# A change to a kernel

A Trainium2 kernel in raw Bass. Each change is traced through the code before it is run; then its result is given, and at the end why.

## The inputs

From the reference program:

~~~python
D_MODEL = 2048
BATCH = 1
SEQ = 256
DEPTH = 2
Q_BLOCK = 128
ROPE_THETA = 500000.0
ROPE_FRACTION_DENOM = 4
NORM_EPS = 1e-6
A_HEADS = 4
A_QK_DIM = 64
A_V_DIM = 128
B_HEADS = 4
B_HEAD_DIM = 128
IDX_HEADS = 8
IDX_DIM = 64
IDX_TOPK_MAX = 256
C_HEADS = 8
C_NOPE_DIM = 128
C_ROPE_DIM = 64
C_QK_DIM = C_NOPE_DIM + C_ROPE_DIM
C_V_DIM = 128
C_KV_RANK = 512
N_BRANCHES = 3
A_OUT = A_HEADS * A_V_DIM
B_OUT = B_HEADS * B_HEAD_DIM
C_OUT = C_HEADS * C_V_DIM
MIX_WIDTH = A_OUT + B_OUT + C_OUT
IN_WIDTHS = (
    A_HEADS * 2 * A_QK_DIM,
    A_HEADS * 2 * A_QK_DIM,
    A_OUT,
    B_HEADS * B_HEAD_DIM,
    B_HEAD_DIM,
    B_HEAD_DIM,
    IDX_HEADS * IDX_DIM,
    IDX_DIM,
    IDX_HEADS,
    C_HEADS * C_QK_DIM,
    C_KV_RANK,
    C_ROPE_DIM,
    N_BRANCHES * D_MODEL,
)
IN_WIDTH = sum(IN_WIDTHS)
D_FF = ((8 * D_MODEL + 3 * 256 - 1) // (3 * 256)) * 256
kernel_name = 'hybrid_gated_diff_dsa_mla_block'
_drawn_inputs = setup_inputs
def setup_inputs(seed: int = 0) -> dict:
    key = jax.random.key(seed)
    ks = jax.random.split(key, 20)
    def nrm(k, shape, scale):
        return jax.random.normal(k, shape, jnp.float32) * scale
    def gain(k, n):
        return 1.0 + 0.02 * jax.random.normal(k, (DEPTH, n), jnp.float32)
    return {
        'x': nrm(ks[0], (BATCH, SEQ, D_MODEL), 1.0),
        'attn_norm': gain(ks[1], D_MODEL),
        'w_in': nrm(ks[2], (DEPTH, D_MODEL, IN_WIDTH), D_MODEL ** -0.5),
        'a_q_norm': gain(ks[3], A_QK_DIM),
        'a_k_norm': gain(ks[4], A_QK_DIM),
        'a_lambda': nrm(ks[5], (DEPTH, 4, A_QK_DIM), 0.1),
        'a_sub_norm': gain(ks[6], A_V_DIM),
        'b_q_norm': gain(ks[7], B_HEAD_DIM),
        'b_k_norm': gain(ks[8], B_HEAD_DIM),
        'idx_k_norm': gain(ks[9], IDX_DIM),
        'c_q_norm': gain(ks[10], C_QK_DIM),
        'c_kv_norm': gain(ks[11], C_KV_RANK),
        'w_kv_b': nrm(ks[12], (DEPTH, C_KV_RANK, C_HEADS * (C_NOPE_DIM + C_V_DIM)), C_KV_RANK ** -0.5),
        'c_k_norm': gain(ks[13], C_QK_DIM),
        'w_branch': nrm(ks[14], (DEPTH, MIX_WIDTH, D_MODEL), MIX_WIDTH ** -0.5),
        'w_out': nrm(ks[15], (DEPTH, D_MODEL, D_MODEL), D_MODEL ** -0.5),
        'ffn_norm': gain(ks[16], D_MODEL),
        'w_gate_up': nrm(ks[17], (DEPTH, D_MODEL, 2 * D_FF), D_MODEL ** -0.5),
        'w_down': nrm(ks[18], (DEPTH, D_FF, D_MODEL), D_FF ** -0.5),
    }
def setup_inputs(seed=0):
    import zlib
    import numpy as np
    out = dict(_drawn_inputs(seed))
    spreads = {}
    factors = {'attn_norm': 3.419,
     'a_q_norm': 8.0,
     'a_k_norm': 8.0,
     'a_sub_norm': 7.711,
     'b_q_norm': 8.0,
     'b_k_norm': 8.0,
     'idx_k_norm': 6.831,
     'c_q_norm': 8.0,
     'c_kv_norm': 8.0,
     'c_k_norm': 8.0,
     'ffn_norm': 2.701}
    for name, (base, spread) in spreads.items():
        noise = np.random.default_rng([zlib.crc32(name.encode()), seed]).standard_normal(out[name].shape)
        drawn = base * np.exp(spread * noise) if base else spread * noise
        out[name] = __import__('jax').numpy.asarray(drawn.astype(out[name].dtype))
    for name, factor in factors.items():
        out[name] = (out[name] * factor).astype(out[name].dtype)
    return out
~~~

## The kernel

This version passes the check below. Parts that the changes do not touch are left out, as marked.

~~~python
import math
from contextlib import ExitStack, contextmanager
import numpy as np
import concourse.bass as bass
from concourse import mybir
from concourse.alu_op_type import AluOpType as ALU
F32 = mybir.dt.float32
F32R = mybir.dt.float32r
ACT = mybir.ActivationFunctionType
AX = mybir.AxisListType.X
ds = bass.ds
P = 128
SEQ, D, DEPTH = 256, 2048, 2
NT = SEQ // P
KT = D // P
A_HEADS, A_QK, A_V = 4, 64, 128
B_HEADS, B_DIM = 4, 128
I_HEADS, I_DIM = 8, 64
C_HEADS, C_NOPE, C_ROPE, C_V, C_RANK = 8, 128, 64, 128, 512
C_QK = C_NOPE + C_ROPE
# ... lines 21 to 24 left out
W_COLS = [2 * A_HEADS * A_QK, 2 * A_HEADS * A_QK, A_HEADS * A_V, B_HEADS * B_DIM, B_DIM, B_DIM,
          I_HEADS * I_DIM, I_DIM, I_HEADS, C_HEADS * C_QK, C_RANK, C_ROPE]
AQ, AK, AV, BQ, BK, BV, IQ, IK, IW, CQ, CKV, CKR, GATES = [sum(W_COLS[:n]) for n in range(len(W_COLS) + 1)]
N = 512
# ... lines 29 to 37 left out
B_KV = B_A + A_HEADS
B_C = B_KV + 1
B_BR = B_C + C_HEADS
# ... lines 41 to 44 left out
assert 0 < STUB <= N and C_HEADS + A_HEADS == NG and NF % 2 == 1
G_A, G_KV, G_C, ACT_GROUPS = B_A, B_A + A_HEADS, B_A + A_HEADS + NC, B_A + NG + NC
# ... lines 47 to 51 left out
MOVES = [(q, i) for q in range(4) for i in range(4)]
# ... lines 53 to 55 left out
ROT = {"a": A_QK // 4, "b": B_DIM // 4, "c": C_ROPE}
ROPE_AT = {"a": 0, "b": 2 * ROT["a"], "c": 2 * (ROT["a"] + ROT["b"])}
ROPE_W = 2 * sum(ROT.values())
GAINS = [("a_q_norm", A_QK), ("a_q_norm", A_QK), ("a_k_norm", A_QK), ("a_k_norm", A_QK), ("a_sub_norm", A_V),
         ("b_q_norm", B_DIM), ("b_k_norm", B_DIM), ("idx_k_norm", I_DIM), ("c_q_norm", C_QK), ("c_k_norm", C_QK)]
GA, _, _, _, GSUB, GBQ, GBK, GIK, GCQ, GCK, G_W = [sum(w for _, w in GAINS[:n]) for n in range(len(GAINS) + 1)]
# ... lines 62 to 70 left out
class Steps:
    def __init__(self, eng, sem, mark):
        self.eng, self.sem, self.mark, self.base, self.n = eng, sem, mark, 0, 0
    def hold(self):
        self.eng.sem_inc(self.mark, 1)
    def __call__(self, ins, wait=True):
        self.n += 1
        ins.then_inc(self.sem, 1)
        if wait:
            self.eng.wait_ge(self.sem, self.base + self.n)
    @contextmanager
    def turn(self, i, count, stride):
        base, n = self.base, self.n
        self.base, self.n = base + n + i * stride, 0
        yield
        assert 0 < self.n < stride, (self.n, stride)
        self.eng.sem_inc(self.sem, stride - self.n)
        self.base, self.n = base, n + count * stride
def hybrid_trunk(nc, x, attn_norm, w_in, a_q_norm, a_k_norm, a_lambda, a_sub_norm, b_q_norm, b_k_norm,
# ... lines 90 to 94 left out
    with ExitStack() as ctx:
        def sb(name, shape, dt=F32):
            return ctx.enter_context(nc.sbuf_tensor(name, shape, dt))
        def sem(name):
            return ctx.enter_context(nc.semaphore(name))
# ... lines 100 to 106 left out
        arena = sb("arena", [P, NT * (GATES + C_HEADS * (C_NOPE + C_V))])
        nat = sb("nat", [P, NT, N])
        tmp = sb("tmp", [P, 1024])
# ... lines 110 to 128 left out
        rsum = sb("rsum", [P, 2, NT])
        krot = sb("krot", [P, NT, C_ROPE])
        rck = sb("rck", [P, NT, C_HEADS])
        proj = arena[:, 0:NT * GATES].rearrange("p (t n) -> p t n", t=NT)
        kv = arena[:, NT * GATES:].rearrange("p (t h n) -> p t h n", t=NT, h=C_HEADS)
# ... lines 134 to 140 stand in the diff
            return small[:, a:a + n]
        qk_n = part(0, 512)
        iq_t, ik_t = part(1024, SEQ), part(1536, SEQ)
        bq_t = proj[:, :, BQ:BQ + 2 * SEQ]
        bq_turned = part(0, NT * N).rearrange("p (q k t s) -> p q k t s", q=4, k=4, t=NT)
        ik_rows = part(1792, NT * P).rearrange("p (t n) -> p t n", t=NT)
        rope_q = part(2048, 2 * NT * C_ROPE).rearrange("p (f t n) -> p f t n", f=2, t=NT)
        qr_all = proj[:, :, IQ:IQ + C_HEADS * C_ROPE]
        kr_all = proj[:, :, AK:AK + C_HEADS * C_ROPE]
        s_sb = part(2304, 2 * KEYS).rearrange("p (m n) -> p m n", m=2)
        c_nope = (part(0, 4 * SEQ).rearrange("p (a n) -> p a n", a=2), proj[:, :, AV:AV + 2 * SEQ])
        c_rope = ((part(1024, 2 * SEQ).rearrange("p (c n) -> p c n", c=2), part(1024, 4 * SEQ).rearrange("p (c n) -> p c n", c=2)),
# ... lines 153 to 159 stand in the diff
        turned, placed = part(2048, NT * N), part(1024, NT * N).rearrange("p (k s) -> p k s", k=4)
        ao_placed = arena[:, NT * GATES:NT * GATES + NT * N].rearrange("p (k s) -> p k s", k=4)
        spare = arena[:, NT * GATES:].rearrange("p (a n) -> p a n", n=NT * N)
        pre_turned, ak_turned = spare[:, 0], part(0, NT * N)
        ckv_placed, aq_t, ak_t = [spare[:, a].rearrange("p (k s) -> p k s", k=4) for a in (1, 2, 3)]
# ... lines 165 to 169 left out
        raw_landed = [sem(f"raw_landed{s}") for s in range(RING)]
        hi_ready, unit_done = sem("hi_ready"), sem("unit_done")
        lo_ready = sem("lo_ready")
        act_emptied, dve_emptied = sem("act_emptied"), sem("dve_emptied")
        attn_landed, const_landed, gains_landed = sem("attn_landed"), sem("const_landed"), sem("gains_landed")
        stored = [sem(f"stored{j}") for j in range(NC)]
        x_ready = [sem(f"x_ready{j}") for j in range(NC)]
        rope_landed = sem("rope_landed")
        half_t, half_hi, half_lo, gcol_out = sem("half_t"), sem("half_hi"), sem("half_lo"), sem("gcol_out")
        zeros_ready, top_rows, top_added = sem("zeros_ready"), sem("top_rows"), sem("top_added")
        pool_const, gcol_t, gains_free = sem("pool_const"), sem("gcol_t"), sem("gains_free")
        dve_step, dve_mark = sem("dve_step"), sem("dve_mark")
        var_ready, root_ready = sem("var_ready"), sem("root_ready")
        rx_ready, rs_ready = sem("rx_ready"), sem("rs_ready")
        gnow_ready = sem("gnow_ready")
        x_t, x_hi, x_lo = sem("x_t"), sem("x_hi"), sem("x_lo")
        m_rows, m_t, m_hi, m_lo = sem("m_rows"), sem("m_t"), sem("m_hi"), sem("m_lo")
        ckv_t, ckv_hi, ckv_lo = sem("ckv_t"), sem("ckv_hi"), sem("ckv_lo")
        ao_rows, ao_t, ao_hi, ao_lo = sem("ao_rows"), sem("ao_t"), sem("ao_hi"), sem("ao_lo")
        i_staged, i_t, i_sb, i_scored, i_relu, i_summed = (sem("i_staged"), sem("i_t"), sem("i_sb"),
                                                           sem("i_scored"), sem("i_relu"), sem("i_summed"))
        lam_dots, lam_exp = sem("lam_dots"), sem("lam_exp")
        head = {h: {n: sem(f"{h}_{n}") for n in ("staged", "qk_t", "qk_sb", "scored", "maxed", "exped", "p_ready",
                                                  "p_t", "p_sb", "o_done", "o_hi", "o_out")} for h in "abc"}
        gate_saved = sem("gate_saved")
        gate_back = [sem(f"gate_back{r}") for r in range(3)]
        gate_open = sem("gate_open")
        m_turned, m_placed = sem("m_turned"), sem("m_placed")
# ... lines 198 to 204 stand in the diff
        r_kv = rs[:, 72:74]
        block = ctx.enter_context(nc.Block())
        def units(l, blk):
            return l * (BLOCKS * UB) + blk * UB
        def lo_count(n, m):
            return n + (m + 1 + RING)
        def bank(pair, t=None, n=N):
            return acc[:, 2 * pair:2 * pair + 2, 0:n] if t is None else acc[:, 2 * pair + t, 0:n]
        @block.sync
        def _(sp):
# ... lines 215 to 226 left out
            def load_gain(l, i):
                at, (name, width) = sum(w for _, w in GAINS[:i]), GAINS[i]
                sp.dma_start(gains[:, at:at + width],
# ... lines 230 to 234 left out
            for l in range(DEPTH):
# ... lines 236 to 254 left out
                for c in range(0, A_HEADS):
# ... lines 256 to 260 left out
                for c in range(0, C_HEADS):
                    n = units(l, B_C) + c * UB
                    for m in range(UB):
                        unit(n, m, win, l, m, GATES + A_HEADS * N + c * N)
# ... lines 265 to 290 left out
        def _(pool):
# ... lines 292 to 301 left out
            def place(dst, blocks, moves=MOVES):
                dst = dst.rearrange("p k (t i s) -> p k t i s", t=NT, i=4)
                src = blocks.rearrange("p (k q t s) -> p k q t s", k=4, q=4, t=NT)
                for q, i in moves:
                    ins = pool.tensor_copy(dst[32 * q:32 * q + 32, :, :, i], src[32 * i:32 * i + 32, :, q])
                return ins
# ... lines 308 to 314 left out
            for l in range(DEPTH):
                pool.wait_ge(aq_rows, l + 1)
                place(aq_t, pre_turned).then_inc(a_placed, 1)
                pool.wait_ge(ckv_rows, l + 1)
                place(ckv_placed, pre_turned).then_inc(ckv_t, 1)
                pool.wait_ge(ak_rows, l + 1)
                place(ak_t, ak_turned).then_inc(a_placed, 1)
                for i in range(2):
                    probs_cols(head["a"], l * A_HEADS + i + 1, 0)
# ... lines 324 to 326 left out
                    for i in range(4):
                        ins = pool.tensor_copy(bq_cols[32 * q:32 * q + 32, :, :, i],
                                               bq_turned[32 * i:32 * i + 32, q].rearrange("p (a e) t s -> p a (e t) s", a=2))
                ins.then_inc(b_placed, 1)
# ... lines 331 to 360 stand in the diff
                    place(placed, turned, MOVES[:6] if j == NC - 1 else MOVES).then_inc(m_placed, 1)
                for j in range(NC):
                    pool.wait_ge(x_turned, l * NC + j + 1)
                    if j == 0:
# ... lines 365 to 367 left out
                    place(placed, turned, MOVES[:8] if j == NC - 1 else MOVES).then_inc(x_placed, 1)
                for j in range(NF):
                    pool.wait_ge(h_t, l * NF + j + 1)
                    place(hid_t[:, 4 * j:4 * j + 4], tmp[:, :]).then_inc(h_sb, 1)
        @block.tensor
        def _(pe):
            def unit(n, m, op, kt, pair, first, last, width=N):
                s = m % RING
                pe.wait_ge(hi_ready, n + (m + 1))
                for k in range(KU):
                    for t in range(NT):
                        for j in range(2):
                            pe.matmul(bank(pair, t, width), op[j][:, kt + k, t * P:(t + 1) * P], w_hi[:, s, k, 0:width],
                                      start=(first and k == 0 and j == 0), stop=False)
                pe.wait_ge(lo_ready, lo_count(n, m))
                for k in range(KU):
                    for t in range(NT):
                        mm = pe.matmul(bank(pair, t, width), op[0][:, kt + k, t * P:(t + 1) * P], w_lo[:, s, k, 0:width],
                                       start=False, stop=(last and k == KU - 1))
                mm.then_inc(unit_done, 1)
            def last_unit(n, m, op, kt, pair, width=N):
# ... lines 389 to 391 left out
                for t in range(NT):
                    for k in range(KU):
                        for j in range(2):
                            pe.matmul(bank(pair, t, width), op[j][:, kt + k, t * P:(t + 1) * P], w_hi[:, s, k, 0:width],
                                      start=False, stop=False)
                    for k in range(KU):
                        mm = pe.matmul(bank(pair, t, width), op[0][:, kt + k, t * P:(t + 1) * P], w_lo[:, s, k, 0:width],
                                       start=False, stop=(k == KU - 1))
                    mm.then_inc(unit_done if t else top_rows, 1)
            def whole(n, m0, op, pair, after, width=N, need=None):
                for m in range(UB):
                    if need:
                        need(m)
                    unit(n, m0 + m, op, KU * m, pair, m == 0, m == UB - 1, width)
                    if m in after:
                        after[m]()
            def rows_to_cols(b0, rows, tiles=4):
                for k in range(tiles):
                    for t in range(NT):
                        at = k * SEQ + t * P
                        mm = pe.transpose(acc[:, b0 + at // 512, at % 512:at % 512 + P],
# ... lines 413 to 442 left out
            def first_half(half):
                for k in (0, 1) if half == 0 else (2, 3):
                    for t in range(NT):
                        at = k * SEQ + t * P
                        mm = pe.transpose(acc[:, 4 + at // 512, at % 512:at % 512 + P], xs[:, t, k * P:(k + 1) * P], ident[:, :])
# ... lines 448 to 451 left out
            for l in range(DEPTH):
# ... lines 453 to 482 left out
                for i in range(PROJ2 // 2):
# ... lines 484 to 486 left out
                    for e in range(2):
                        pe.wait_ge(act_emptied, g + (e + 1))
                        def pair_t():
                            if h + e == l * PROJ2:
                                pe.wait_ge(i_staged, l + 1)
                                for t in range(NT):
                                    pe.transpose(acc[:, 4, SEQ + t * P:SEQ + (t + 1) * P], ik_rows[:, t], ident[:, :])
                                    pe.transpose(acc[:, 5, t * P:(t + 1) * P], proj[:, t, BK:BK + P], ident[:, :])
                            at = IQ + (i * 2 + e) * P
                            for t in range(NT):
                                mm = pe.transpose(acc[:, 4, t * P:(t + 1) * P], proj[:, t, at:at + P], ident[:, :])
# ... lines 498 to 506 left out
                A = head["a"]
                for i in range(A_HEADS // 2):
                    n = units(l, B_A + i * 2)
                    g = l * ACT_GROUPS + G_A + i * 2
                    h = l * A_HEADS + i * 2
                    for e in range(2):
                        pe.wait_ge(act_emptied, g + (e + 1))
                        def a_scores():
# ... lines 515 to 517 left out
                            for m in range(2):
                                r = slice(64 * m, 64 * m + 64)
                                scores(acc[:, 5 + m, 0:KEYS], [aq_t[r, i * 2 + e]], [ak_t[r, i * 2 + e]],
                                       A["scored"] if m else None)
                        def a_out(i):
                            pe.wait_ge(A["p_sb"], l * A_HEADS + i + 1)
                            pe.wait_ge(A["o_out"], l * A_HEADS + i + 1)
                            pt = p_t[:, 0]
                            v_rows = proj[:, :, AV + i * A_V:AV + (i + 1) * A_V]
# ... lines 527 to 532 left out
                for j in range(NC):
# ... lines 534 to 536 left out
                    if j == NC - 1:
                        pe.wait_ge(A["o_out"], (l + 1) * A_HEADS + 1)
                    for u in range(2):
                        unit(n, 2 * j + u, opb, KU * u, j % 2, u == 0, u == 1)
                        if (j, u) == (0, 1):
                            a_out(A_HEADS - 1)
                B, C = head["b"], head["c"]
                for i in range(C_HEADS // 2):
                    n = units(l, B_C + i * 2)
                    g = l * ACT_GROUPS + G_C + i * 2
                    h = l * C_HEADS + i * 2
                    hb = l * B_HEADS + i
                    for e in range(2):
# ... lines 550 to 556 stand in the diff
                                cq = CQ + hc * C_QK + C_ROPE
                                if e == 0:
                                    pe.transpose(acc[:, 5, t * P:(t + 1) * P], qr_all[:, t, i * P:(i + 1) * P], ident[:, :])
                                    pe.transpose(acc[:, 5, SEQ + t * P:SEQ + (t + 1) * P],
                                                 kr_all[:, t, i * P:(i + 1) * P], ident[:, :])
                                pe.transpose(acc[:, 4, t * P:(t + 1) * P], proj[:, t, cq:cq + C_NOPE], ident[:, :])
                                mm = pe.transpose(acc[:, 4, SEQ + t * P:SEQ + (t + 1) * P], kv[:, t, hc, 0:C_NOPE],
# ... lines 564 to 573 stand in the diff
                        def c_out(hc):
                            pe.wait_ge(C["p_sb"], l * C_HEADS + hc + 1)
                            pe.wait_ge(C["o_out"], l * C_HEADS + hc + 1)
                            out_t(4 if hc == C_HEADS - 1 else 7, kv[:, :, hc, C_NOPE:], p_t[:, 0], C["o_done"])
                        def b_scores():
                            pe.wait_ge(b_placed, l + 1)
                            pe.wait_ge(B["o_out"], hb + 1)
                            scores(acc[:, 5, 0:KEYS], [bq_t[:, i // 2, i % 2 * SEQ:(i % 2 + 1) * SEQ]], [bk_t[:, :]], B["scored"])
# ... lines 582 to 588 stand in the diff
                def branches(n, j, after):
                    for r, (pair, k0, us) in enumerate(((0, 4, (0, 1)), (3, 8, (2, 3, 4, 5)), (1, 0, (6, 7)))):
                        pe.wait_ge(dve_emptied, l * DVE_GROUPS + j * 3 + (r + 1))
                        if after is first_chunk:
                            if r == 0:
# ... lines 594 to 597 left out
                        for u in us:
                            if after is first_chunk and u < 2:
                                pe.wait_ge(B["o_out"], (l + 1) * B_HEADS + u)
                            if after is first_chunk and u in (2, 5):
                                pe.wait_ge(C["o_out"], (l + 1) * C_HEADS + (0 if u == 2 else 1))
                            unit(n, u, opb, k0 + KU * (u - us[0]), pair, u == us[0], u == us[-1])
                            if u in after:
                                after[u]()
                first_chunk = {1: lambda: c_out(C_HEADS - 1)}
# ... lines 607 to 654 left out
        def _(act):
# ... lines 656 to 697 left out
            for l in range(DEPTH):
# ... lines 699 to 732 left out
                def leave_proj(n, m, pair, col, width=N):
                    done(n, m)
                    act.wait_ge(rx_ready, l * 2 + 1)
                    for t in range(NT):
                        ins = copy(proj[:, t, ds(col, width)], bank(pair, t, width), rx[:, t:t + 1])
# ... lines 738 to 747 left out
                for i in range(PROJ2 // 2):
                    n, nq = bases(l, PROJ1 + i * 2)
                    h = l * PROJ2 + i * 2
                    for e in range(2):
# ... lines 752 to 761 left out
                        def leave(n):
                            leave_proj(n, e * UB + 7, e, (PROJ1 + PROJ2 - 1 - e - 2 * i) * N, N if i or e else STUB)
# ... lines 764 to 768 left out
                        through(n, nq, e * UB, {4: pair_sb, 6: pair_relu, 7: leave} |
# ... lines 770 to 788 left out
                A, B, C = head["a"], head["b"], head["c"]
                for i in range(A_HEADS // 2):
                    n, nq = bases(l, B_A + i * 2)
                    h = l * A_HEADS + i * 2
                    for e in range(2):
                        def a_o(i):
                            act.wait_ge(A["o_done"], l * A_HEADS + i + 1)
                            copy(proj[:, :, AQ + i * A_V:AQ + (i + 1) * A_V],
                                 acc[:, 7, 0:SEQ].rearrange("p (t n) -> p t n", t=NT)).then_inc(A["o_out"], 1)
                        def leave(n):
                            save_gate(n, e * UB + 7, e, l * ACT_GROUPS + i * 2 + (2 + G_A + e + 1),
                                      l * NG + i * 2 + e, l * (NG * 16) + i * 32 + (16 * e + 16))
                        through(n, nq, e * UB, {3: lambda n: exps(A, h + (e + 1), (0, 1)),
                                                7: leave} | ({1: lambda n: a_o(i * 2 + e - 1)} if i + e else {}))
# ... lines 803 to 807 left out
                through(n, nq, 0, {m: (lambda n, m=m: leave_kv(m)) for m in (1, 3, 5, 7)} |
                        {2: lambda n: a_o(A_HEADS - 1), 6: lambda n: root(l * ROOTS + 3, stats[:, 0:34], root_sb[:, 0:34])})
                def load_gate(r, piece, j):
                    act.dma_start(gates[:, ds(piece, 1)].rearrange("p k n -> p (k n)"),
                                  gate_store[ds(l * NG + BRANCH_ORDER[r] * NC + j, 1)].rearrange("a p n -> p (a n)"))\
                        .then_inc(gate_back[r], 16)
                for i in range(C_HEADS // 2):
                    n, nq = bases(l, B_C + i * 2)
                    h = l * C_HEADS + i * 2
# ... lines 817 to 823 stand in the diff
                                for m in range(2):
                                    r = slice(C_ROPE * m, C_ROPE * (m + 1))
                                    copy(c_rope[0][m][r, 1, 0:SEQ], acc[r, 5, 0:SEQ])
                                copy(c_rope[0][0][:, 0], acc[:, 5, SEQ:2 * SEQ])
                            copy(c_nope[0][:, :, e * SEQ:(e + 1) * SEQ], acc[:, 4, :].rearrange("p (a s) -> p a s", a=2))\
                                .then_inc(C["qk_sb"], 1)
                        def c_exps(n):
                            exps(C, h + (e + 1), (0,))
                        def b_exps(n):
                            exps(B, hb + 1, (1,))
                        def b_o(n):
                            act.wait_ge(B["o_done"], hb + 1)
                            copy(opb[0][:, ds(i + A_HEADS, 1), :].rearrange("p a s -> p (a s)"),
                                 acc[:, 5, 0:SEQ]).then_inc(B["o_hi"], 1)
                        def c_o(hc):
                            act.wait_ge(C["o_done"], l * C_HEADS + hc + 1)
                            copy(opb[0][:, A_HEADS + B_HEADS + hc], acc[:, 4 if hc == C_HEADS - 1 else 7, 0:SEQ])\
                                .then_inc(C["o_hi"], 1)
# ... lines 842 to 858 stand in the diff
                            after[3] = lambda n: root(l * ROOTS + 4, stats[:, 34:42], root_sb[:, 34:42])
                        through(n, nq, e * UB, after)
                def open_piece(r):
                    act.wait_ge(gate_back[r], l * (NC * 16) + 16)
                    g = gates[:, FIRST_PIECES[r]]
# ... lines 864 to 888 left out
                def all_saved(n):
                    c_o(C_HEADS - 1)
                    act.wait_ge(gate_saved, (l + 1) * (NG * 16) + 16)
                    open_piece(0)
                def ao_and_load(n):
                    act.wait_ge(ao_t, l + 1)
                    copy(opb[0][:, 0:4], ao_placed).then_inc(ao_hi, 1)
                    load_gate(0, 2, 1)
                def open_and_load_1(n):
                    open_piece(1)
                    load_gate(1, 3, 1)
                def open_and_load_2(n):
                    open_piece(2)
                    load_gate(2, 4, 1)
                n, nq = bases(l, B_BR)
                through(n, nq, 0, {1: all_saved, 2: ao_and_load, 4: open_and_load_1, 5: open_and_load_2})
                for j in range(1, NC - 1):
                    n, nq = bases(l, B_BR + j)
                    def open_and_load(n):
                        open_chunk(j)
                        load_gate(0, 4 * j + 2, j + 1)
                    through(n, nq, 0, {5: lambda n: merged_hi(j - 1), 2: open_and_load,
                                       4: lambda n: load_gate(1, 4 * j + 3, j + 1),
                                       6: lambda n: load_gate(2, 4 * j + 4, j + 1)})
# ... lines 913 to 961 left out
        def _(dve):
            step = Steps(dve, dve_step, dve_mark)
            def wait(s, v):
                dve.wait_ge(s, v)
# ... lines 966 to 971 left out
            def gain(at, d, h):
                return gains[:, at:at + d].unsqueeze(1).unsqueeze(1).to_broadcast([P, NT, h, d])
            def heads(ap, h):
                return ap.rearrange("p t (h d) -> p t h d", h=h)
            def turn(blocks, rows):
                return dve.transpose(blocks.rearrange("p (b t s) -> p t b s", b=N // 32, t=NT),
                                     rows.rearrange("p t (b s) -> p t b s", s=32))
            def squares(src, dst):
                h, d = src.shape[2], src.shape[3]
                v = tmp[:, 0:NT * h * d].rearrange("p (t h d) -> p t h d", t=NT, h=h)
                step(tt(v, src, src, ALU.mult))
                step(dve.tensor_reduce(dst, v, AX, ALU.add))
            def rope(X, h, rot, at):
                half = rot // 2
                ta = tmp[:, 0:NT * h * rot].rearrange("p (t h d) -> p t h d", t=NT, h=h)
                tb = tmp[:, 512:512 + NT * h * rot].rearrange("p (t h d) -> p t h d", t=NT, h=h)
                cc, ss = rope_sb[:, :, at:at + rot], rope_sb[:, :, at + rot:at + 2 * rot]
# ... lines 989 to 994 left out
            def reciprocal_roots(value, a, b, out, ready):
                v, r, y, z = stats[:, a:b], root_sb[:, a:b], tmp[:, 0:b - a], tmp[:, 64:64 + b - a]
# ... lines 997 to 1002 left out
            def chunk_squares(j):
                v = tmp[:, 0:NT * N].rearrange("p (t n) -> p t n", t=NT)
# ... lines 1005 to 1023 left out
            def softmax_in(S, value, b0, maps, scale, mask):
                m0, m1 = maps[0], maps[-1] + 1
                k = m1 - m0
                wait(S["scored"], value)
# ... lines 1028 to 1082 left out
            for l in range(DEPTH):
                A, B, C = head["a"], head["b"], head["c"]
# ... lines 1085 to 1131 left out
                def latent_tables():
                    half, at = C_ROPE // 2, ROPE_AT["c"]
# ... lines 1134 to 1136 left out
                    step(tt(rope_q[:, 0], cc, g(0, C_ROPE), ALU.mult), False)
                    step(tt(rope_q[:, 1, :, 0:half], ss[:, :, 0:half], g(half, half), ALU.mult), False)
                    step(tt(rope_q[:, 1, :, half:], ss[:, :, half:], g(0, half), ALU.mult), False)
                    nope = slice(GCK + C_ROPE, GCK + C_QK)
                    step(tt(gains[:, nope], gains[:, nope], gains[:, GCQ + C_ROPE:GCQ + C_QK], ALU.mult))
# ... lines 1142 to 1150 left out
                through(units(l, 2), 0, {0: [lambdas],
                                         1: [lambda: projected_squares(AK, proj[:, :, AQ:AK], 8, s_a[:, :, 0:8])]})
                through(units(l, 3), 0, {0: [latent_tables],
                                         1: [lambda: projected_squares(AV, proj[:, :, AK:AV], 8, s_a[:, :, 8:16])]})
                through(units(l, 4), 0, {})
                through(units(l, 5), 0, {
                    1: [lambda: projected_squares(BK, proj[:, :, BQ:BK], 4, stats[:, 34:42].rearrange("p (t h) -> p t h", t=NT)),
                        lambda: projected_squares(BV, proj[:, :, BK:BV], 1, stats[:, 42:44].rearrange("p (t h) -> p t h", t=NT))]})
                projected(PROJ1 - 1)
                squares(heads(proj[:, :, IK:IW], 1), stats[:, 32:34].rearrange("p (t h) -> p t h", t=NT))
# ... lines 1161 to 1169 left out
                def normed(X, h, d, r, g, rot, at):
                    step(tt(X, X, bc(r, d), ALU.mult))
                    step(tt(X, X, g, ALU.mult))
                    rope(X, h, rot, at)
                def index_rows():
                    normed(heads(proj[:, :, IK:IW], 1), 1, I_DIM, r_ik, gain(GIK, I_DIM, 1), ROT["a"], ROPE_AT["a"])
                    for m in range(2):
                        step(dve.tensor_copy(ik_rows[:, :, m * I_DIM:(m + 1) * I_DIM], proj[:, :, IK:IW]), False)
                    rope(heads(proj[:, :, IQ:IK], I_HEADS), I_HEADS, ROT["a"], ROPE_AT["a"])
                def index_weights():
                    step(dve.tensor_scalar(iws[:, :, :], proj[:, :, IW:IW + I_HEADS], I_HEADS ** -0.5 * I_DIM ** -0.5,
                                           None, ALU.mult), False)
                    step(dve.memset(score_i[:, :], 0.0))
                def norm_bk():
                    normed(heads(proj[:, :, BK:BV], 1), 1, B_DIM, r_bk, gain(GBK, B_DIM, 1), ROT["b"], ROPE_AT["b"])
                kr = krot[:, :, :].unsqueeze(2)
                def latent_squares():
                    projected(PROJ1 + 1)
                    squares(heads(proj[:, :, CKV:CKR], 1), stats[:, 24:26].rearrange("p (t h) -> p t h", t=NT))
                    squares(heads(proj[:, :, CKR:GATES], 1), stats[:, 42:44].rearrange("p (t h) -> p t h", t=NT))
                def shared_k():
                    projected(PROJ1)
                    step(tt(kr, heads(proj[:, :, CKR:GATES], 1), gain(GCK, C_ROPE, 1), ALU.mult))
                    rope(kr, 1, C_ROPE, ROPE_AT["c"])
                for i in range(PROJ2):
                    n = units(l, PROJ1 + i)
                    def norm_a():
                        a4 = heads(proj[:, :, ds(AQ + i * (4 * A_QK), 4 * A_QK)], 4)
                        g4 = gains[:, ds(GA + i * A_QK, A_QK)].unsqueeze(1).unsqueeze(1).to_broadcast([P, NT, 4, A_QK])
                        normed(a4, 4, A_QK, r_a[:, :, ds(i * 4, 4)], g4, ROT["a"], ROPE_AT["a"])
                    def norm_b():
                        b1 = heads(proj[:, :, ds(BQ + i * B_DIM, B_DIM)], 1)
# ... lines 1202 to 1213 left out
                    def turn_ckv():
                        wait(a_placed, l * 2 + 1)
                        turn(pre_turned, proj[:, :, CKV:CKR]).then_inc(ckv_rows, 1)
# ... lines 1217 to 1229 left out
                    if i == 1:
                        after[4] = [lambda: turn(pre_turned, proj[:, :, AQ:AK]).then_inc(aq_rows, 1)]
                    if i == PROJ2 - 1:
                        after[3].insert(0, lambda: turn(ak_turned, proj[:, :, AK:AV]).then_inc(ak_rows, 1))
# ... lines 1234 to 1244 left out
                def ao_squares(i):
                    wait(A["o_out"], l * A_HEADS + i + 2)
                    squares(heads(proj[:, :, AQ + i * A_V:AQ + (i + 1) * A_V], 1), s_ao[:, :, i:i + 1])
# ... lines 1248 to 1250 left out
                for i in range(A_HEADS):
                    h = l * A_HEADS + i
                    n = units(l, B_A + i)
                    def cq_squares():
                        at = CQ + i * (2 * C_QK)
                        squares(heads(proj[:, :, at:at + 2 * C_QK], 2), s_cq[:, :, i * 2:i * 2 + 2])
                    def q_rope():
                        half, at = C_ROPE // 2, CQ + i * (2 * C_QK)
                        X = heads(proj[:, :, at:at + 2 * C_QK], 2)
                        ta = tmp[:, 0:2 * P].rearrange("p (t h d) -> p t h d", t=NT, h=2)
                        tb = tmp[:, 512:512 + 2 * P].rearrange("p (t h d) -> p t h d", t=NT, h=2)
                        cc, ss = rope_q[:, 0], rope_q[:, 1]
                        step(tt(ta, X[:, :, :, 0:C_ROPE], over(cc, 2), ALU.mult), False)
                        step(tt(tb[:, :, :, 0:half], X[:, :, :, half:C_ROPE], over(ss[:, :, 0:half], 2), ALU.mult), False)
                        step(tt(tb[:, :, :, half:], X[:, :, :, 0:half], over(ss[:, :, half:], 2), ALU.mult))
                        step(tt(heads(qr_all[:, :, i * P:(i + 1) * P], 2), ta, tb, ALU.add))
                    def turn_bq():
                        wait(a_placed, l * 2 + 2)
                        for k in range(B_HEADS):
                            ins = dve.transpose(bq_turned[:, :, k].rearrange("p q t s -> p t q s"),
                                                proj[:, :, BQ + k * P:BQ + (k + 1) * P].rearrange("p t (q s) -> p t q s", s=32))
                        ins.then_inc(bq_rows, 1)
                    def q_zeros():
                        for m in range(2):
                            r = slice(C_ROPE * (1 - m), C_ROPE * (2 - m))
# ... lines 1276 to 1301 left out
                    rounds = TOPK // 8 // A_HEADS
# ... lines 1303 to 1308 left out
                    if i == A_HEADS - 1:
                        after[7].append(mask)
                    through(n, 0, after, UB, {3: [a_in], 4: [a_probs]})
                def means():
                    step(mean(0, 16, C_QK), False)
                    step(mean(16, 24, A_V), False)
                    step(mean(24, 26, C_RANK))
                    step(dve.reciprocal(stats[:, 44:46], stats[:, 24:26]))
                def k_squares(j):
                    wait(act_emptied, l * ACT_GROUPS + (2 + G_KV + j + 1))
                    squares(kv[:, :, 2 * j:2 * j + 2, 0:C_NOPE], s_ck[j // 2][:, :, j % 2 * 2:j % 2 * 2 + 2])
                def k_means(b):
# ... lines 1321 to 1323 left out
                    mean(26 + 8 * b, 34 + 8 * b, C_QK).then_inc(var_ready, 1)
                    wait(var_ready, l * ROOTS + 3 + b)
                def k_roots(b):
# ... lines 1327 to 1329 left out
                    if b == 0:
                        step(dve.tensor_scalar(rs[:, 48:64], rs[:, 48:64], C_QK ** -0.5, None, ALU.mult))
                    step(tt(heads(kr_all[:, :, b * 4 * C_ROPE:(b + 1) * 4 * C_ROPE], 4), over(krot[:, :, :], 4),
                            bc(r_ck[b], C_ROPE), ALU.mult))
                    step(tt(rck[:, :, 4 * b:4 * b + 4], r_ck[b], r_kv.unsqueeze(2).to_broadcast([P, NT, 4]), ALU.mult))
                def stage_k(hc):
                    for t in range(NT):
                        k, v = kv[:, t, hc, 0:C_NOPE], kv[:, t, hc, C_NOPE:]
# ... lines 1338 to 1346 stand in the diff
                                            6: [lambda: k_roots(0)], 7: [lambda: stage_k(0)]})
                for hc in range(C_HEADS):
                    i, e = hc // 2, hc % 2
                    h, hb = l * C_HEADS + hc, l * B_HEADS + i
                    def c_in():
                        wait(C["scored"], h + 1)
# ... lines 1353 to 1359 left out
                        ins.then_inc(C["maxed"], 1)
# ... lines 1361 to 1364 left out
                    def c_lo(hc):
                        out_lo(C, l * C_HEADS + hc + 1, 4 if hc == C_HEADS - 1 else 7, A_HEADS + B_HEADS + hc)
                    def ao_norm(i):
                        for t in range(NT):
                            o = proj[:, t, AQ + i * A_V:AQ + (i + 1) * A_V]
                            step(dve.scalar_tensor_tensor(o, o, r_ao[:, t, i:i + 1], gains[:, GSUB:GSUB + A_V],
                                                          ALU.mult, ALU.mult), t == 1)
                    def turn_head(blocks, rows):
                        return dve.transpose(blocks.rearrange("p q t s -> p t q s"),
                                             rows.rearrange("p t (q s) -> p t q s", s=32))
                    def turn_probs(S, value, m):
                        softmax_out(S, value, m)
# ... lines 1377 to 1389 stand in the diff
                        turn_head(cr_turned[:, :, 0], kr_all[:, :, at:at + P])
                        turn_head(cr_turned[:, :, 1], qr_all[:, :, at:at + P]).then_inc(cr_rows, 1)
                    before = {4: [c_in], 5: [lambda: turn_probs(C, h + 1, 0)]}
                    after = {m: [] for m in range(UB)}
                    if hc == 0:
                        after[0] += [lambda: k_squares(2)]
# ... lines 1396 to 1422 stand in the diff
                m_ = nat[:, :, :]
                def merge_part(j, n, e0, r, piece):
                    pair, last = ((0, 1), (3, 5), (1, 7))[r]
                    wait(unit_done, n + (RING + last + 1))
# ... lines 1427 to 1430 left out
                    tt(t_row if r else m_, bank(pair), gate, ALU.mult).then_inc(dve_emptied, 1)
# ... lines 1432 to 1440 left out
                def merged_turn(j):
                    wait(m_rows, l * NC + j + 1)
                    turn(turned, nat).then_inc(m_turned, 1)
                def ao_split():
                    wait(ao_hi, l + 1)
                    tt(opb[1][:, 0:4], ao_placed, opb[0][:, 0:4].bitcast(F32), ALU.subtract).then_inc(ao_lo, 1)
                e0 = l * DVE_GROUPS
                after = {m: [lambda r=r: merge_part(0, units(l, B_BR), e0, r, FIRST_PIECES[r])]
                         for r, m in enumerate((3, 6, 7))}
                after[2] = [lambda: c_lo(C_HEADS - 1)]
# ... lines 1451 to 1460 left out
                def x_chunk(j):
# ... lines 1462 to 1465 left out
                    turn(turned, xs[:, :, c]).then_inc(x_turned, 1)
# ... lines 1467 to 1488 left out
                def up_part(j, n):
# ... lines 1490 to 1498 left out
                    turn(tmp[:, :], nat).then_inc(h_t, 1)
# ... lines 1500 to 1507 left out
                with dve.Fori(1, NF - 1) as j, step.turn(j - 1, NF - 2, 16):
# ... lines 1509 to 1546 left out
~~~

## The check

Each version is built for the chip and then run in the instruction-level simulator with its race detector on. The run must end, and the outputs must be finite and agree with the reference within bounds. A version can fail by a data race, a semaphore race, a deadlock, NaN or inf, wrong values, a read of memory that it has not written, or a refusal by the build. The simulator fills memory that was never written with NaN and refuses most reads of bytes that still belong to an earlier tile.

## Change 1, to the kernel above

~~~diff
--- before.py
+++ after.py
@@ -134,7 +134,7 @@
         kv_rows = arena[:, NT * GATES:].rearrange("p (t n) -> p t n", t=NT)
         gates = arena[:, A_HEADS * A_V:A_HEADS * A_V + 13 * NT * N].rearrange("p (k n) -> p k n", n=NT * N)
         BRANCH_ORDER = (1, 2, 0)
-        FIRST_PIECES = (0, 1, 5)
+        FIRST_PIECES = (1, 0, 5)
         hid_t = arena[:, 0:4 * NF * SEQ].rearrange("p (k s) -> p k s", k=4 * NF)
         lamb = small[:, 3840:4096].rearrange("p (f d) -> p f d", f=4)
         def part(a, n):
@@ -153,7 +153,7 @@
                   (proj[:, 0, CKV:CKV + 2 * SEQ].rearrange("p (c n) -> p c n", c=2), proj[:, :, CKV:CKV + 2 * SEQ]))
         p_turned = [s_sb[:, m].rearrange("p (q j s) -> p q j s", q=4, j=3) for m in range(2)]
         def c_set(pair):
-            return 1 if pair == 2 else 0
+            return pair % 2
         c_turned = tmp[:, :].rearrange("p (q k t s) -> p q k t s", q=4, k=4, t=NT)
         cr_turned = kv[:, :, 0, :].rearrange("p c (q t s) -> p q c t s", q=4, t=NT)
         e_sb = part(3072, 2 * KEYS).rearrange("p (m n) -> p m n", m=2)
@@ -198,7 +198,7 @@
         x_turned, x_placed = sem("x_turned"), sem("x_placed")
         aq_rows, ak_rows, a_placed, ckv_rows = sem("aq_rows"), sem("ak_rows"), sem("a_placed"), sem("ckv_rows")
         bq_rows, b_placed = sem("bq_rows"), sem("b_placed")
-        c_rows, cr_rows, c_placed = sem("c_rows"), sem("cr_rows"), sem("c_placed")
+        c_rows, cr_rows, c_placed, c_moved = sem("c_rows"), sem("cr_rows"), sem("c_placed"), sem("c_moved")
         sig_ready, h_t, h_sb, jit_hi, jit_lo = (sem("sig_ready"), sem("h_t"), sem("h_sb"), sem("jit_hi"), sem("jit_lo"))
         r_cq = rs[:, 48:64].rearrange("p (t h) -> p t h", t=NT)
         r_ao = rs[:, 64:72].rearrange("p (t h) -> p t h", t=NT)
@@ -331,30 +331,32 @@
                 for i in range(2, A_HEADS):
                     probs_cols(head["a"], l * A_HEADS + i + 1, 0)
                 def pair_nope(pair):
-                    pool.wait_ge(c_rows, l * 2 + pair - 1)
+                    pool.wait_ge(c_rows, l * (C_HEADS // 2 - 1) + pair)
                     nope = c_nope[c_set(pair)].rearrange("p a (m i s) -> p a m i s", i=4, s=32)
                     for q in range(4):
                         for i in range(4):
-                            pool.tensor_copy(nope[32 * q:32 * q + 32, :, :, i],
-                                             c_turned[32 * i:32 * i + 32, q].rearrange("p (a e) t s -> p a (e t) s", a=2))
+                            ins = pool.tensor_copy(nope[32 * q:32 * q + 32, :, :, i],
+                                                   c_turned[32 * i:32 * i + 32, q].rearrange("p (a e) t s -> p a (e t) s", a=2))
+                    ins.then_inc(c_moved, 1)
                 def pair_rope(pair):
-                    pool.wait_ge(cr_rows, l * 2 + pair - 1)
+                    pool.wait_ge(cr_rows, l * (C_HEADS // 2 - 1) + pair)
                     for q in range(4):
                         rope_t = c_rope[c_set(pair)][q // 2][:, :, 0:SEQ].rearrange("p c (t i s) -> p c t i s", t=NT, i=4)
                         for i in range(4):
                             ins = pool.tensor_copy(rope_t[32 * q:32 * q + 32, :, :, i], cr_turned[32 * i:32 * i + 32, q])
                     ins.then_inc(c_placed, 1)
                 for hc in range(C_HEADS):
-                    if hc % 2 == 0 and hc in (2, 4):
-                        pair_nope(hc // 2 + 1)
-                    if hc == 6:
-                        pool.wait_ge(ao_rows, l + 1)
-                        place(ao_placed, tmp[:, :]).then_inc(ao_t, 1)
-                    if hc in (3, 5):
-                        pair_rope(hc // 2 + 1)
+                    if hc in (1, 3, 5):
+                        pair_nope((hc + 1) // 2)
                     if hc % 2 == 1:
                         probs_cols(head["b"], l * B_HEADS + hc // 2 + 1, 1)
                     probs_cols(head["c"], l * C_HEADS + hc + 1, 0)
+                    if hc in (1, 3, 5):
+                        pair_rope((hc + 1) // 2)
+                    if hc == 5:
+                        pool.wait_ge(ao_rows, l + 1)
+                        pool.wait_ge(c_placed, (l + 1) * (C_HEADS // 2 - 1))
+                        place(ao_placed, tmp[:, :]).then_inc(ao_t, 1)
                 for j in range(NC):
                     pool.wait_ge(m_turned, l * NC + j + 1)
                     pool.wait_ge(m_lo, l * NC + j + 1)
@@ -550,7 +552,7 @@
                         pe.wait_ge(act_emptied, g + (e + 1))
                         hc = i * 2 + e
                         def c_t():
-                            pe.wait_ge(C["staged"], l * 4 + hc + 1)
+                            pe.wait_ge(C["staged"], l * 2 + hc + 1)
                             if e == 0:
                                 pe.wait_ge(B["o_out"], hb + 1)
                             for t in range(NT):
@@ -564,10 +566,10 @@
                                                   ident[:, :])
                             mm.then_inc(C["qk_t"], 1)
                         def c_scores():
-                            if i < 2:
-                                pe.wait_ge(C["qk_sb"], l * 4 + hc + 1)
+                            if i == 0:
+                                pe.wait_ge(C["qk_sb"], l * 2 + hc + 1)
                             else:
-                                pe.wait_ge(c_placed, l * 2 + i - 1)
+                                pe.wait_ge(c_placed, l * (C_HEADS // 2 - 1) + i)
                             nope = c_nope[c_set(i)][:, :, e * SEQ:(e + 1) * SEQ]
                             rope_t = c_rope[c_set(i)][e][:, :, 0:SEQ]
                             scores(acc[:, 6, 0:KEYS], [nope[:, 0], rope_t[:, 1]], [nope[:, 1], rope_t[:, 0]], C["scored"])
@@ -582,7 +584,7 @@
                         def b_out():
                             pe.wait_ge(B["p_sb"], hb + 1)
                             out_t(5, proj[:, :, BV:BV + P], p_t[:, 1], B["o_done"])
-                        after = ({2: c_t} if i < 2 else {}) | {3: c_scores, 5 if e == 0 else 6: b_scores if e == 0 else b_out}
+                        after = ({2: c_t} if i == 0 else {}) | {3: c_scores, 5 if e == 0 else 6: b_scores if e == 0 else b_out}
                         if hc:
                             after[1] = lambda: c_out(hc - 1)
                         whole(n, e * UB, opa, e, after)
@@ -817,7 +819,7 @@
                     hb = l * B_HEADS + i
                     for e in range(2):
                         def c_qk_sb(n):
-                            act.wait_ge(C["qk_t"], l * 4 + i * 2 + e + 1)
+                            act.wait_ge(C["qk_t"], l * 2 + e + 1)
                             if i == 0 and e == 0:
                                 act.wait_ge(b_placed, l + 1)
                             if e == 0:
@@ -842,17 +844,17 @@
                         def leave(n):
                             save_gate(n, e * UB + 7, e, l * ACT_GROUPS + i * 2 + (2 + G_C + e + 1),
                                       l * NG + i * 2 + (A_HEADS + e), l * (NG * 16) + i * 32 + (16 * (A_HEADS + e) + 16))
-                        def first_gates(n):
-                            act.wait_ge(C["scored"], l * C_HEADS + C_HEADS - 2)
-                            act.wait_ge(cr_rows, l * 2 + 2)
-                            load_gate(0, FIRST_PIECES[0], 0)
-                            load_gate(2, FIRST_PIECES[2], 0)
                         def b_o_and_load(n):
                             b_o(n)
+                            load_gate(0, FIRST_PIECES[0], 0)
+                        def leave_and_load(n):
+                            leave(n)
+                            act.wait_ge(C["scored"], (l + 1) * C_HEADS)
                             load_gate(1, FIRST_PIECES[1], 0)
-                        after = ({2: c_qk_sb} if i < 2 else {}) | {4: c_exps, 6: b_exps if e == 0 else b_o, 7: leave}
-                        if i == C_HEADS // 2 - 1:
-                            after |= {6: b_o_and_load} if e else {5: first_gates}
+                            load_gate(2, FIRST_PIECES[2], 0)
+                        after = ({2: c_qk_sb} if i == 0 else {}) | {4: c_exps, 6: b_exps if e == 0 else b_o, 7: leave}
+                        if i * 2 + e == C_HEADS - 1:
+                            after |= {6: b_o_and_load, 7: leave_and_load}
                         if i + e:
                             after[1] = lambda n: c_o(i * 2 + e - 1)
                         if h + e == l * C_HEADS:
@@ -1338,9 +1340,9 @@
                         step(dve.tensor_scalar(v, v, r_kv[:, t:t + 1], None, ALU.mult), False)
                         ins = dve.scalar_tensor_tensor(k, k, rck[:, t, hc:hc + 1], gains[:, GCK + C_ROPE:GCK + C_QK],
                                                        ALU.mult, ALU.mult)
-                        if t == 0 or hc > 3:
+                        if t == 0 or hc > 1:
                             step(ins, t == 1)
-                    if hc < 4:
+                    if hc < 2:
                         ins.then_inc(C["staged"], 1)
                 through(units(l, B_KV), 0, {3: [lambda: ao_squares(A_HEADS - 1), lambda: k_squares(0)], 4: [means],
                                             5: [lambda: k_squares(1), lambda: k_means(0)],
@@ -1377,13 +1379,16 @@
                         wait(S["p_ready"], value)
                         dve.transpose(p_turned[m].rearrange("p q j s -> p j q s"),
                                       e_sb[:, m].rearrange("p (j q s) -> p j q s", j=3, q=4)).then_inc(S["p_t"], 1)
+                    def turn_ao():
+                        wait(c_moved, (l + 1) * (C_HEADS // 2 - 1))
+                        turn(tmp[:, :], proj[:, :, 0:A_HEADS * A_V]).then_inc(ao_rows, 1)
                     def turn_q():
                         for m in range(2):
-                            at = CQ + (hc + 3 + m) * C_QK + C_ROPE
+                            at = CQ + (hc + 2 + m) * C_QK + C_ROPE
                             turn_head(c_turned[:, :, m], proj[:, :, at:at + C_NOPE])
                     def turn_k():
                         for m in range(2):
-                            ins = turn_head(c_turned[:, :, 2 + m], kv[:, :, hc + 3 + m, 0:C_NOPE])
+                            ins = turn_head(c_turned[:, :, 2 + m], kv[:, :, hc + 2 + m, 0:C_NOPE])
                         ins.then_inc(c_rows, 1)
                     def turn_rope():
                         at = (i + 1) * P
@@ -1396,27 +1401,27 @@
                         after[1] += [lambda: k_squares(3), lambda: k_means(1)]
                         after[2] += [lambda: stage_k(1)]
                         after[3] += [lambda: k_roots(1)]
-                        after[6] += [lambda: stage_k(2)]
-                        after[7] += [lambda: stage_k(3)]
+                        after[4] += [lambda: stage_k(2)]
+                        after[6] += [lambda: stage_k(3)]
                     else:
                         after[2] += [lambda: c_lo(hc - 1)]
                     if e == 0:
                         before[6] = [lambda: softmax_in(B, hb + 1, 5, (1,), B_DIM ** -0.5, score_i[:, :])]
                         if hc in (2, 4):
-                            after[7] += [turn_rope]
+                            after[0] += [lambda: stage_k(hc + 2)]
+                            after[1] += [lambda: stage_k(hc + 3)]
+                        if hc < C_HEADS - 2:
+                            after[6] += [turn_q]
+                            after[7] += [turn_k]
                     else:
                         after[1] += [lambda: turn_probs(B, hb + 1, 1)]
-                        if hc in (1, 3):
-                            after[2] += [lambda: stage_k(hc + 3)]
-                            after[3] += [lambda: stage_k(hc + 4)]
-                            after[6] += [turn_q]
+                        if hc < C_HEADS - 1:
+                            after[2] += [turn_rope]
                         after[7] += [lambda: out_lo(B, hb + 1, 5, A_HEADS + i)]
-                        if hc in (1, 3):
-                            after[7] += [turn_k]
                     if 2 <= hc <= 5:
                         after[3] += [lambda: ao_norm(hc - 2)]
                     if hc == 5:
-                        after[7] += [lambda: turn(tmp[:, :], proj[:, :, 0:A_HEADS * A_V]).then_inc(ao_rows, 1)]
+                        after[7] += [turn_ao]
                     if hc == C_HEADS - 1:
                         after[7] += [lambda: dve.sem_inc(gains_free, 1)]
                     through(units(l, B_C + hc), 0, after, UB, before)
~~~

### Trace

1. The hunks, in order.
- `FIRST_PIECES` goes from (0, 1, 5) to (1, 0, 5): arena pieces of the first gates.
- `c_set` becomes `pair % 2`: sets `c_nope`/`c_rope`, in `small` or in `proj`.
- New semaphore `c_moved`.
- Pool: pairs 1, 2, 3 are moved (`c_rows`, `cr_rows`, `c_placed`); `place(ao_placed, ...)` moves to the end of hc 5.
- PE: `c_t` only for i == 0; `staged`, `qk_sb`, `c_placed` thresholds.
- ACT: `qk_t` threshold; gate loads at hc 7, m 6 and 7.
- DVE: `stage_k` increments `staged` for hc < 2; new `turn_ao`; `turn_q`, `turn_k`, `turn_rope` and `stage_k` move.

2. Counts per layer. `turn_k` is appended for `hc < C_HEADS - 2` with e == 0: hc 0, 2, 4, three `c_rows`. `turn_rope` for odd hc below 7: 1, 3, 5, three `cr_rows`. Pool runs pairs (1+1)//2=1, 2, 3 and waits for `l*3 + pair`. `c_moved` and `c_placed` get three each; PE waits `l*3 + i`, i = 1, 2, 3. `staged`, `qk_t` and `qk_sb` get two each, from heads 0 and 1; thresholds `l*2+hc+1` and `l*2+e+1` match. Layer 1 begins at 3 or 2. All agree.

3. Head indices. At hc 0 `turn_q` and `turn_k` take heads 2 and 3; at hc 2, 4 and 5; at hc 4, 6 and 7. K must be scaled first. At hc 0 `stage_k(2)` is in after[4], `stage_k(3)` in after[6], and `turn_k` in after[7]. At hc 2, `stage_k(4)` and `stage_k(5)` are in after[0] and after[1]; at hc 4, heads 6 and 7 likewise. `k_roots(1)` runs in after[3] of hc 0, before head 4. For hc > 1 the last write goes through `step(ins, t == 1)`, which waits, and that wait is what makes the same-engine read safe; the Trainium skill's VectorE page says DRAIN alone does not make a same-engine read-after-write safe. `turn_rope` takes `(i + 1) * P`: pairs 1, 2, 3.

4. Does `turn_rope` at hc 1 destroy head 0? `cr_turned` is `kv[:, :, 0, :]`, K and V of head 0. PE reads that V in `c_out(0)`, after[1] of hc 1. In DVE's after[2] list `c_lo(0)` is appended first (the `else` branch), before `turn_rope`. `c_lo` takes the output of `c_out(0)`; the body of `out_lo` is left out, but subtracting the finished result needs `o_done`, through ACT's `o_hi`. K of head 0 was transposed before `scored`. No overwrite shows.

5. Can `c_turned` (all of `tmp`) be rewritten under Pool? `turn_q` at hc 2 comes in after[6]. Before it, `c_in` of hc 2 waits `C["scored"]` l*8+3. PE's scores of head 2 wait `c_placed` l*3+1, incremented by Pool's last copy of `pair_rope(1)`, issued after `pair_nope(1)`. Each Q7 core runs its shares in order, and completion needs all eight cores, so the nope reads are over. hc 4 goes the same way through `c_placed` 2. After hc 4, `turn_ao` waits `c_moved` for all three. Other writers of `tmp` in the window, `k_squares(3)` and `k_roots(1)`, precede after[6] of hc 0. In the printed lines `ao_norm`, `stage_k` and `turn_probs` name no `tmp`; the softmax bodies are left out.

6. `cr_turned` again: hc 3's `turn_rope` follows `c_in` of hc 2, so `pair_rope(1)` is done; hc 5's follows head 4's scores, so `pair_rope(2)` is done.

7. Operand sets. Pair 1 now uses set 1: `proj` AV and CKV. AV was last read by `a_out(3)`; DVE's `ao_squares(3)` waits `A["o_out"]` l*4+5 in B_KV, before `c_rows` 1. Pair 2 rewrites set 0: `c_rows` 2 is incremented at DVE hc 2 after[7], after `scored` 3, so heads 0 and 1 have been scored. Pair 3 rewrites set 1: `c_rows` 3 comes after `scored` 5, past heads 2 and 3. The zero halves of c = 1: Pool writes rows 0-63 of view 0 and 64-127 of view 1; the rest comes from `q_zeros`, in the A loop, ahead of either use. Its last lines are left out, but no hunk moves it.

8. Bank 6 with `c_t` gone for pair 1: `c_scores(hc)` follows `c_out(hc-1)`, which waits `p_sb`, and that follows the softmax read of the bank.

9. `ao_placed` is arena 10000 to 11024: heads 0 to 3 at t = 0, including half of `cr_turned`. Pool's own `pair_rope(3)` reads it; `pool.wait_ge(c_placed, (l + 1) * 3)` sits between. V of heads 1 to 3 was consumed by hc 4, and `ao_rows` is incremented at DVE hc 5 after[7]. The wait order there: `c_moved` 3 comes from Pool's first work of hc 5, which needs only `c_rows` 3 from hc 4. No cycle. Pool at hc 1 needs `c_rows` 1 (DVE hc 0), then both probabilities and `cr_rows` 1 (DVE hc 1), none of which needs `c_placed`. No cycle there either.

10. Gate loads. GATES = 5000, AK = 512, AV = 1024, BQ = 1536, BV = 2176, IQ = 2304. Piece 1 is arena 1536 to 2560: BQ, BK, BV and the first 256 of IQ at t 0. It loads after `b_o`, which waits for the last `B["o_done"]`; on PE that matmul follows all B scores and head 7's scores, hence `cr_rows` 3. Pieces 0 (512 to 1536) and 5 (5632 to 6656) hold AK, AV and part of BQ at t 1; both wait `C["scored"]` (l+1)*8, the last read of set 1. That wait also replaces the deleted `cr_rows` wait. AQ at t 1 ends at 5512, outside piece 5. Set 1's CKV starts at 4424, in piece 3, loaded later.

11. DRAM side: r = 0 reads gate 4 (head 0), r = 1 gate 8 (head 4), r = 2 gate 0. `save_gate` at hc 6 and 7 is passed 16*(4+hc)+16, which with the base 16 in `all_saved` covers every earlier save. `open_piece` and `merge_part` both index `FIRST_PIECES[r]`, so the swap is consistent.

12. Weighing: no fault was found. The riskiest access is Pool's read of `tmp` and `cr_turned` beside DVE's rewrites; the `c_placed` wait in `c_scores`, followed by `wait(C["scored"], h + 1)`, closes it, and `turn_ao` adds `c_moved`. What remains is the unprinted softmax and `through` bodies. The forecast is a pass.

Verdict before the run: it passes the check (chance of passing: 82 in 100).

### Result

The version passed the check. It also gave the right result on a Trainium2 chip.

## Why change 1 passed

A near version failed with a data race:

~~~text
RaceCondition: Single-core race (core 0)
WRITE(arena) without proper synchronization with prior op READ(arena) which is Pool instruction #363, but this WRITE is only synchronized with Pool instructions through #346.
Prior Instruction I-2532 :  PL TensorCopy wait:S[cr_rows]>=3 out=[dt.float32@arena_set+4424:[[14096, 32], [128, 4], [1, 32]]] in=[dt.float32@arena_set+10000:[[14096, 32], [2048, 2], [1, 64]]] 
Current Instruction I-2549 :  PL TensorCopy wait:S[ao_rows]>=1 out=[dt.float32@arena_set+10000:[[14096, 32], [128, 8], [1, 32]]] in=[dt.float32@tmp_set:[[1024, 32], [256, 4], [1, 64]]] 
~~~

From that version to this one:

~~~diff
--- before.py
+++ after.py
@@ -356,4 +356,5 @@
                     if hc == 5:
                         pool.wait_ge(ao_rows, l + 1)
+                        pool.wait_ge(c_placed, (l + 1) * (C_HEADS // 2 - 1))
                         place(ao_placed, tmp[:, :]).then_inc(ao_t, 1)
                 for j in range(NC):
~~~

The weak place is Pool's move of `ao_placed` at the end of hc 5. `ao_placed` begins at arena column 10000, and `cr_turned`, which is `kv[:, :, 0, :]`, begins there too. So `place(ao_placed, tmp[:, :])` overwrites cells that `pair_rope(3)` has just read on the same engine.

The line that keeps this right is `pool.wait_ge(c_placed, (l + 1) * (C_HEADS // 2 - 1))`. In layer 0 it waits for 3, which the last copy of `pair_rope(3)` reaches on completion.

The near version differs only by that line. Its message names I-2532, with `cr_rows>=3` and an input at arena+10000, so the first copy of `pair_rope(3)`. It also names I-2549, with `ao_rows>=1` and an output at arena+10000, so the start of the `place`. The `ao_rows` wait does reach back into Pool, through `turn_ao`'s wait on `c_moved`. But `c_moved` comes from `pair_nope(3)`, issued before `pair_rope(3)`. `out_lo(B, hb + 1, 5, A_HEADS + i)`, ahead of `turn_ao` in after[7], needs the result of `b_out`, which waits for `B["p_sb"]`, so it likely reaches a little further, to `probs_cols` of head B, also issued before `pair_rope(3)`. The message's limit, #346, is likely the last copy of that `probs_cols` (its body is left out), while the read is #363.

The rule comes from the message: for the race detector, Pool program order does not order these accesses, and a completion semaphore does. The near version on a chip: not run.

The trace in hindsight. The forecast was right. Step 9 decided it: it places `ao_placed` at 10000 to 11024 over half of `cr_turned`, and names the `c_placed` wait between the two Pool moves.

Step 5 is false in "Other writers of `tmp` in the window, `k_squares(3)` and `k_roots(1)`": `k_squares(2)`, in after[0] of hc 0, writes `tmp` too. It also precedes after[6], so the conclusion stands.

Step 4 rested on the left-out body of `out_lo`, step 5 on left-out softmax and `reciprocal_roots` lines, step 7 on the end of `q_zeros`, step 8 on the softmax reads, and step 11 on the body of `save_gate`. For the check, the pass settles the doubts that step 12 left about the softmax and `through` bodies.

To carry over. When a Pool move is placed after another Pool move that reads the cells it overwrites, check which completion the new move waits for: a wait that reaches back only to an earlier Pool instruction does not cover the reader in between.
